# Second token tile's expert-input modulation moved from Vector to Scalar and GpSimd, in both MoE layers

A Trainium2 kernel in raw Bass, reviewed for correctness before it was run.

## The reference

~~~python
import jax, jax.numpy as jnp
from jax import lax
import numpy as np
D_MODEL = 1024
BATCH = 1
SEQ = 256
DEPTH = 2
GRID_W = 64
CTX_LEN = 256
NA_HEADS = 8
NA_HEAD_DIM = 64
NA_WIDTH = NA_HEADS * NA_HEAD_DIM
NA_KR_MAX = 8
NA_KC = 16
SC_WIDTH = D_MODEL - NA_WIDTH
SC_CONV_W = 3
IN_WIDTH = 3 * NA_WIDTH + 3 * SC_WIDTH
CONF_CONV_W = 31
N_EXPERTS = 16
N_GROUPS = 4
EXPERTS_PER_GROUP = N_EXPERTS // N_GROUPS
TOP_K = 2
EXPERT_FF = 512
N_EVEN = (DEPTH + 1) // 2
N_ODD = DEPTH // 2
EPS = 1e-6
kernel_name = "hybrid_natten_shortconv_conformer_grouped_moe_dit"
def rms_norm(x, g):
    xf = x.astype(jnp.float32)
    y = xf * lax.rsqrt(jnp.mean(xf * xf, axis=-1, keepdims=True) + EPS)
    return (y * g.astype(jnp.float32)).astype(x.dtype)
def layer_norm(x, g, b):
    xf = x.astype(jnp.float32)
    mu = jnp.mean(xf, axis=-1, keepdims=True)
    var = jnp.mean(jnp.square(xf - mu), axis=-1, keepdims=True)
    y = (xf - mu) * lax.rsqrt(var + EPS) * g.astype(jnp.float32) + b.astype(jnp.float32)
    return y.astype(x.dtype)
def modulate(h, shift, scale):
    return h * (1 + scale) + shift
def depthwise_conv(x, w):
    k, ch = w.shape
    return lax.conv_general_dilated(
        x, w[:, None, :].astype(x.dtype), window_strides=(1,),
        padding=[((k - 1) // 2, k // 2)],
        dimension_numbers=("NWC", "WIO", "NWC"), feature_group_count=ch)
def split_heads(t):
    return t.reshape(t.shape[0], t.shape[1], NA_HEADS, NA_HEAD_DIM)
def neighbourhood_attention(q, k, v, k_ctx, v_ctx, rpb):
    b, s, h, dh = q.shape
    rows = s // GRID_W
    kr = min(NA_KR_MAX, rows)
    scale = dh ** -0.5
    qg = q.reshape(b, rows, GRID_W, h, dh)
    kg = k.reshape(b, rows, GRID_W, h, dh)
    vg = v.reshape(b, rows, GRID_W, h, dh)
    cols = np.arange(GRID_W)
    col_start = np.clip(cols - NA_KC // 2, 0, GRID_W - NA_KC)
    col_idx = col_start[:, None] + np.arange(NA_KC)[None, :]
    dc = col_idx - cols[:, None] + (NA_KC - 1)
    rpb_c = rpb.astype(jnp.float32)[:, :, dc]
    def row_block(r):
        rs = jnp.clip(r - kr // 2, 0, rows - kr)
        q_r = lax.dynamic_index_in_dim(qg, r, axis=1, keepdims=False)
        k_rows = lax.dynamic_slice_in_dim(kg, rs, kr, axis=1)
        v_rows = lax.dynamic_slice_in_dim(vg, rs, kr, axis=1)
        k_nb = k_rows[:, :, col_idx]
        v_nb = v_rows[:, :, col_idx]
        dr = rs + jnp.arange(kr) - r + (NA_KR_MAX - 1)
        bias = jnp.transpose(rpb_c[:, dr], (0, 2, 1, 3))
        s_loc = jnp.einsum("bwhd,brwkhd->bhwrk", q_r, k_nb).astype(jnp.float32) * scale + bias[None]
        s_loc = s_loc.reshape(b, h, GRID_W, kr * NA_KC)
        s_ctx = jnp.einsum("bwhd,blhd->bhwl", q_r, k_ctx).astype(jnp.float32) * scale
        p = jax.nn.softmax(jnp.concatenate([s_loc, s_ctx], axis=-1), axis=-1).astype(v.dtype)
        p_loc = p[..., :kr * NA_KC].reshape(b, h, GRID_W, kr, NA_KC)
        p_ctx = p[..., kr * NA_KC:]
        return (jnp.einsum("bhwrk,brwkhd->bwhd", p_loc, v_nb)
                + jnp.einsum("bhwl,blhd->bwhd", p_ctx, v_ctx))
    out = lax.map(row_block, jnp.arange(rows))
    return jnp.transpose(out, (1, 0, 2, 3, 4)).reshape(b, s, h * dh)
def context_attention(q, k, v):
    b, l, h, dh = q.shape
    s = jnp.einsum("blhd,bmhd->bhlm", q, k).astype(jnp.float32) * dh ** -0.5
    p = jax.nn.softmax(s, axis=-1).astype(v.dtype)
    return jnp.einsum("bhlm,bmhd->blhd", p, v).reshape(b, l, h * dh)
SPLITS = [NA_WIDTH, 2 * NA_WIDTH, 3 * NA_WIDTH, 3 * NA_WIDTH + SC_WIDTH, 3 * NA_WIDTH + 2 * SC_WIDTH]
def even_mixer(hx, hc, w_in, rpb, conv_w, w_out, ctx_live):
    q, k, v, gb, gc, hb = jnp.split(hx @ w_in, SPLITS, axis=-1)
    if ctx_live:
        qc, k_c, v_c, gbc, gcc, hbc = jnp.split(hc @ w_in, SPLITS, axis=-1)
    else:
        k_c, v_c = jnp.split(hc @ w_in[:, NA_WIDTH:3 * NA_WIDTH], 2, axis=-1)
    k_c, v_c = split_heads(k_c), split_heads(v_c)
    a_x = neighbourhood_attention(split_heads(q), split_heads(k), split_heads(v), k_c, v_c, rpb)
    b_x = gb * depthwise_conv(gc * hb, conv_w)
    y_x = jnp.concatenate([a_x, b_x], axis=-1) @ w_out
    if not ctx_live:
        return y_x, None
    a_c = context_attention(split_heads(qc), k_c, v_c)
    b_c = gbc * depthwise_conv(gcc * hbc, conv_w)
    y_c = jnp.concatenate([a_c, b_c], axis=-1) @ w_out
    return y_x, y_c
def conformer_conv(h, pw1_w, pw1_b, dw_w, dw_b, ln_g, ln_b, pw2_w, pw2_b):
    a, g = jnp.split(h @ pw1_w + pw1_b, 2, axis=-1)
    u = a * jax.nn.sigmoid(g)
    u = depthwise_conv(u, dw_w) + dw_b
    u = jax.nn.silu(layer_norm(u, ln_g, ln_b))
    return u @ pw2_w + pw2_b
def route(t, router_w, router_b):
    n = t.shape[0]
    scores = jax.nn.sigmoid((t @ router_w).astype(jnp.float32))
    sel = (scores + router_b.astype(jnp.float32)).reshape(n, N_GROUPS, EXPERTS_PER_GROUP)
    grp_score = jnp.sum(lax.top_k(sel, TOP_K)[0], axis=-1)
    g_star = jnp.argmax(grp_score, axis=-1)
    in_grp = jnp.take_along_axis(sel, g_star[:, None, None], axis=1)[:, 0]
    _, loc = lax.top_k(in_grp, TOP_K)
    idx = g_star[:, None] * EXPERTS_PER_GROUP + loc
    w = jnp.take_along_axis(scores, idx, axis=-1)
    w = w / jnp.sum(w, axis=-1, keepdims=True)
    return jnp.sum(jax.nn.one_hot(idx, N_EXPERTS, dtype=jnp.float32) * w[..., None], axis=1)
def moe_ffn(h, router_w, router_b, w1, w3, w2):
    shape = h.shape
    t = h.reshape(-1, shape[-1])
    gates = route(t, router_w, router_b).astype(t.dtype)
    out = jnp.zeros_like(t)
    for e in range(N_EXPERTS):
        y = (jax.nn.silu(t @ w1[e]) * (t @ w3[e])) @ w2[e]
        out = out + gates[:, e:e + 1] * y
    return out.reshape(shape)
def setup_inputs(seed: int = 0) -> dict:
    key = jax.random.key(seed)
    ks = iter(jax.random.split(key, 32))
    nrm = lambda shape, s: jax.random.normal(next(ks), shape, jnp.float32) * s
    d = D_MODEL
    return {
        "x": nrm((BATCH, SEQ, d), 1.0),
        "c": nrm((BATCH, d), 1.0),
        "ctx": nrm((BATCH, CTX_LEN, d), 1.0),
        "c_ctx": nrm((d,), 1.0),
        "norm1_g": 1.0 + nrm((DEPTH, d), 0.02),
        "norm2_g": 1.0 + nrm((DEPTH, d), 0.02),
        "w_mod": nrm((DEPTH, d, 6 * d), 0.5 * d ** -0.5),
        "b_mod": nrm((DEPTH, 6 * d), 0.02),
        "na_w_in": nrm((N_EVEN, d, IN_WIDTH), d ** -0.5),
        "na_rpb": nrm((N_EVEN, NA_HEADS, 2 * NA_KR_MAX - 1, 2 * NA_KC - 1), 0.02),
        "sc_conv_w": nrm((N_EVEN, SC_CONV_W, SC_WIDTH), SC_CONV_W ** -0.5),
        "ab_w_out": nrm((N_EVEN, d, d), d ** -0.5),
        "cf_pw1_w": nrm((N_ODD, d, 2 * d), d ** -0.5),
        "cf_pw1_b": nrm((N_ODD, 2 * d), 0.02),
        "cf_dw_w": nrm((N_ODD, CONF_CONV_W, d), CONF_CONV_W ** -0.5),
        "cf_dw_b": nrm((N_ODD, d), 0.02),
        "cf_ln_g": 1.0 + nrm((N_ODD, d), 0.02),
        "cf_ln_b": nrm((N_ODD, d), 0.02),
        "cf_pw2_w": nrm((N_ODD, d, d), d ** -0.5),
        "cf_pw2_b": nrm((N_ODD, d), 0.02),
        "router_w": nrm((d, N_EXPERTS), d ** -0.5),
        "router_b": nrm((N_EXPERTS,), 0.01),
        "moe_w1": nrm((DEPTH, N_EXPERTS, d, EXPERT_FF), d ** -0.5),
        "moe_w3": nrm((DEPTH, N_EXPERTS, d, EXPERT_FF), d ** -0.5),
        "moe_w2": nrm((DEPTH, N_EXPERTS, EXPERT_FF, d), EXPERT_FF ** -0.5),
        "final_g": 1.0 + nrm((d,), 0.02),
    }
def reference(x, c, ctx, c_ctx, norm1_g, norm2_g, w_mod, b_mod, na_w_in, na_rpb, sc_conv_w,
              ab_w_out, cf_pw1_w, cf_pw1_b, cf_dw_w, cf_dw_b, cf_ln_g, cf_ln_b, cf_pw2_w,
              cf_pw2_b, router_w, router_b, moe_w1, moe_w3, moe_w2, final_g):
    silu_c = jax.nn.silu(c)
    silu_cc = jax.nn.silu(c_ctx)
    cs = ctx
    for i in range(DEPTH):
        j = i // 2
        even = i % 2 == 0
        ctx_live = any(m % 2 == 0 for m in range(i + 1, DEPTH))
        mx = (silu_c @ w_mod[i] + b_mod[i])[:, None, :]
        sh1, sc1, g1, sh2, sc2, g2 = jnp.split(mx, 6, axis=-1)
        hx = modulate(rms_norm(x, norm1_g[i]), sh1, sc1)
        if even or ctx_live:
            mc = silu_cc @ w_mod[i] + b_mod[i]
            csh1, csc1, cg1, csh2, csc2, cg2 = jnp.split(mc, 6, axis=-1)
            hc = modulate(rms_norm(cs, norm1_g[i]), csh1, csc1)
        if even:
            y_x, y_c = even_mixer(hx, hc, na_w_in[j], na_rpb[j], sc_conv_w[j], ab_w_out[j], ctx_live)
        else:
            conf = (cf_pw1_w[j], cf_pw1_b[j], cf_dw_w[j], cf_dw_b[j], cf_ln_g[j], cf_ln_b[j],
                    cf_pw2_w[j], cf_pw2_b[j])
            y_x = conformer_conv(hx, *conf)
            y_c = conformer_conv(hc, *conf) if ctx_live else None
        x = x + g1 * y_x
        x = x + g2 * moe_ffn(modulate(rms_norm(x, norm2_g[i]), sh2, sc2),
                             router_w, router_b, moe_w1[i], moe_w3[i], moe_w2[i])
        if ctx_live:
            cs = cs + cg1 * y_c
            cs = cs + cg2 * moe_ffn(modulate(rms_norm(cs, norm2_g[i]), csh2, csc2),
                                    router_w, router_b, moe_w1[i], moe_w3[i], moe_w2[i])
    return rms_norm(x, final_g)
_drawn_inputs = setup_inputs
def setup_inputs(seed=0):
    import zlib
    import numpy as np
    out = dict(_drawn_inputs(seed))
    spreads = {}
    factors = {'na_rpb': 64.0,
     'cf_pw1_b': 5.407,
     'cf_ln_g': 16.992,
     'cf_ln_b': 7.218,
     'cf_pw2_b': 13.894,
     'final_g': 8.093}
    for name, (base, spread) in spreads.items():
        noise = np.random.default_rng([zlib.crc32(name.encode()), seed]).standard_normal(out[name].shape)
        drawn = base * np.exp(spread * noise) if base else spread * noise
        out[name] = __import__('jax').numpy.asarray(drawn.astype(out[name].dtype))
    for name, factor in factors.items():
        out[name] = (out[name] * factor).astype(out[name].dtype)
    return out
~~~

## The kernel before

This version passed the check below.

Parts that the change does not touch are left out, as marked.

~~~python
from contextlib import ExitStack
from dataclasses import dataclass
import concourse.bass as bass
from concourse import mybir
F32 = mybir.dt.float32
F32R = mybir.dt.float32r
I32 = mybir.dt.int32
ALU = mybir.AluOpType
ACT = mybir.ActivationFunctionType
AX = mybir.AxisListType
P = 128
D = 1024
KC = D // P
SEQ = 256
CTX = 256
NT = SEQ // P
HALF = 512
GRID_W = 64
ROWS = SEQ // GRID_W
HEADS = 8
DH = 64
NA = HEADS * DH
KCOL = 16
SC = D - NA
TAPS = 31
PAD = (TAPS - 1) // 2
EXPERTS = 16
GROUPS = 4
PER_GROUP = EXPERTS // GROUPS
FF = 512
FC = FF // P
WIDE_ROW = 4 * P
EPS = 1e-6
UNIT = 1024
RAW = 8
SPL = 6
BLOCK = 256
DENSE = 2
RING = RAW + 2 * SPL
GATE1, SHIFT2, GAIN2, SPARE = 2, 3, 4, 5
LENT = tuple(RING + v for v in (SPARE, GATE1, GAIN2, SHIFT2))
MODS = 12
SUMMED = range(2, 5)
QUAD = 32
QW = D // 4
C_ID, C_TRI, C_ROW = 0, P, 2 * P
C_MASK = C_ROW + WIDE_ROW
C_PRIO = C_MASK + GRID_W
C_LOW = C_PRIO + GROUPS
C_OFF = C_LOW + PER_GROUP ** 2
C_STACK = C_OFF + PER_GROUP ** 2
C_KEY = C_STACK + QUAD
C_FULL = C_KEY + EXPERTS
C_N = C_FULL + EXPERTS
R_C, R_CC, R_G, R_B, R_CONV, R_PW1, R_DWB, R_LNG, R_LNB = 0, 8, 16, 24, 40, 52, 68, 76, 84
R_N = 92
R_EARLY = R_CONV
FIXED = (4, 8)
FIXED_KEY = (2.0 ** 17, 2.0 ** 16)
SHIFTS = 4
STEPS = (TAPS + SHIFTS - 1) // SHIFTS
REP = SEQ + SHIFTS * (STEPS - 1)
UPAD = SEQ + 32
BW, BY, BX, BT, BG = (0, 1), (2, 3), (4, 5), 6, 7
# ... lines 65 to 102 left out
FIRST = first_stream()
SECOND = second_stream()
SECOND_U = len(FIRST)
MOD_AT = [base + i for base, stream in ((0, FIRST), (SECOND_U, SECOND)) for i, u in enumerate(stream) if by_tensor(u)]
# ... lines 107 to 110 left out
LATE = tuple(u + RAW for u in range(len(FIRST) - 2 * RAW, len(FIRST) - RAW) if FIRST[u][0] == "w")[-2:]
W_IN = sum(u[0] == "w" and u[1] == "in" for u in FIRST)
W_FIRST = sum(u[0] == "w" for u in FIRST)
W_SECOND = sum(u[0] == "w" for u in SECOND)
SECOND_W = W_FIRST
SECOND_AT = [SECOND_U + i for i, u in enumerate(SECOND) if not by_tensor(u)]
SLOTS = 64
CAP = {"D": 2 * SLOTS, "S": SLOTS, "P": SLOTS // 2}
SUBS = {"D": ((0, 0), (0, 1)), "S": ((0, 0), (0, 1)), "P": ((0, 0), (0, 1), (1, 0), (1, 1))}
SPREAD_AT = {"D": (4, 6), "S": (4, 6), "P": (3, 5, 7, 9)}
# ... lines 121 to 173 left out
D_, S_, P_ = CAP["D"], CAP["S"], CAP["P"]
MAIN = Plan([[("S", 0, (0,), (1,))],
# ... lines 176 to 180 left out
OVER = Plan([[("D", S_, (0,))],
# ... lines 182 to 187 left out
TURNS = max(MAIN.n_turns, OVER.n_turns)
BATCH_MAX = max(MAIN.batch_n + OVER.batch_n)
N_UNITS = MAIN.n_units
def ring_plan():
# ... lines 192 to 198 left out
    def experts(L, raws, n_split):
        begin = [] if L else [(RING + SPARE, ("mods", 0, SPARE))]
        for n in range(n_split - SPL, n_split):
            begin += [(RAW + n % SPL, ("split", n)), (RAW + SPL + n % SPL, ("split", n))]
        begin += [(s, None) for s in raws]
        if L:
            begin.append((RING + SPARE, None))
        begin += [(s, ("mods", L, s - RING)) for s in LENT if s != RING + SPARE]
        for d, u in enumerate(MAIN.order):
            if d < len(begin):
# ... lines 209 to 221 left out
SLOT, BEFORE, FILLED, FILLS = ring_plan()
SPILL_RING = SPL
# ... lines 224 to 245 left out
def program(nc, x, c, ctx, c_ctx, norm1_g, norm2_g, w_mod, b_mod, na_w_in, na_rpb, sc_conv_w, ab_w_out,
            cf_pw1_w, cf_pw1_b, cf_dw_w, cf_dw_b, cf_ln_g, cf_ln_b, cf_pw2_w, cf_pw2_b, router_w, router_b,
            moe_w1, moe_w3, moe_w2, final_g, consts, bias_scratch, mod_scratch, out):
    with ExitStack() as stack:
        def sb(name, shape, dt=F32):
            return stack.enter_context(nc.sbuf_tensor(name, shape, dt))
        def sem(name):
            return stack.enter_context(nc.semaphore(name))
        ring_at = nc.sbuf_base + 31 & ~31
        sb("ring", [P, RING, UNIT])
        mods_at = nc.sbuf_base
        mods = sb("mods", [P, 6 * D])
        assert mods_at == ring_at + RING * UNIT * 4
        xres = sb("xres", [P, NT, D])
# ... lines 260 to 273 left out
        rb = sb("rb", [P, EXPERTS])
        stat = sb("stat", [P, 3, 4])
        flag = sb("flag", [P, 2, EXPERTS + 1], I32)
        pair = sb("pair", [P, KC, QUAD])
# ... lines 278 to 320 left out
        ytmp = at("ytmp", [P, 2, BLOCK], 30.5)
        gain = at("gain", [P, NT, D], 0)
        htok = at("htok", [P, NT, D], 39)
        pick = at("pick", [P, NT, TURNS, 2, SLOTS], 8, F32R)
        xg = at("xg", [P, 2, KC, BATCH_MAX], 27)
# ... lines 326 to 360 left out
        ps = stack.enter_context(nc.psum_tensor("ps", [P, 8, HALF], F32))
# ... lines 362 to 369 left out
        raw_in = {i: sem(f"raw_in{i}") for i in (*range(RING), *LENT)}
        w_rounded = sem("w_rounded")
        unit_done = sem("unit_done")
        tensor_unit = sem("tensor_unit")
        w_used = sem("w_used")
        mod_bias_in = sem("mod_bias_in")
        rows_clear = sem("rows_clear")
        mod_row = sem("mod_row")
        mod_summed = sem("mod_summed")
        mod_out = [sem("mod_out0"), sem("mod_out1")]
        mod_in = [sem(f"mod_in{i}") for i in range(4)]
        final_in = sem("final_in")
        ones_set = sem("ones_set")
        rows_T = sem("rows_T")
        cols_set = sem("cols_set")
        pair_set = sem("pair_set")
        x_normed = sem("x_normed")
        early_ctx = sem("early_ctx")
        xT_set = sem("xT_set")
        rows_copied = sem("rows_copied")
        early_cols = sem("early_cols")
        early_h = sem("early_h")
        early_rounded = sem("early_rounded")
        early_rest = sem("early_rest")
        squares = sem("squares")
        meansq = sem("meansq")
        root = sem("root")
        h_set = sem("h_set")
        h_T = sem("h_T")
        hT_rounded = sem("hT_rounded")
        hT_rest = sem("hT_rest")
        proj = sem("proj")
        proj_taken = sem("proj_taken")
        proj_vec = sem("proj_vec")
        b_set = sem("b_set")
        b_rounded = sem("b_rounded")
        rpb_set = sem("rpb_set")
        rpb_in = sem("rpb_in")
        rpb_out = sem("rpb_out")
        bias_in = [sem(f"bias_in{i}") for i in range(HEADS // 2)]
        bias_masked = sem("bias_masked")
        k_rounded = sem("k_rounded")
        k_rest = sem("k_rest")
        q_rest = sem("q_rest")
        scores = sem("scores")
        biased = sem("biased")
        exped = sem("exped")
        normed = sem("normed")
        prob_T = sem("prob_T")
        probT_set = sem("probT_set")
        attended = sem("attended")
        a_rounded = sem("a_rounded")
        a_rest = sem("a_rest")
        x_mixed = sem("x_mixed")
        vec = sem("vec")
        chosen = sem("chosen")
        ht_rounded = sem("ht_rounded")
# ... lines 427 to 464 left out
        }
        def dense(tile, n, h=None):
            return tile[:, n % SPL, :].rearrange("p (k n) -> p k n", k=KC // DENSE)
        def raw_unit(u):
            return raw[:, SLOT["dense", u], :]
        def unit_in(eng, u):
            eng.wait_ge(raw_in[SLOT["dense", u]], FILLED["dense", u])
        def mod_filled(eng, v):
            eng.wait_ge(mod_in[v % 4], 16 * sum(1 for i in range(2, v + 1) if i % 4 == v % 4 and i not in (5, 11)))
        def tile_done(eng, n):
# ... lines 475 to 478 left out
        def _(eng):
            def free(key):
# ... lines 481 to 483 left out
                if prior[0] == "mods":
                    L = prior[1]
# ... lines 486 to 491 left out
                    else:
                        eng.wait_ge(h_set, 4 * L + 2)
                    return
                if prior[0] == "split":
# ... lines 496 to 579 left out
            eng.wait_ge(out_done, 16 * NT)
        @block.gpsimd
        def _(eng):
            nc.gpsimd.memset(ones[:], 1.0).then_inc(ones_set, 1)
            nc.gpsimd.memset(rpbt[:], 0.0).then_inc(rpb_set, 1)
            nc.gpsimd.memset(pair[:], 0.0).then_inc(rows_clear, 1)
            nc.gpsimd.memset(bmr[:], 0.0).then_inc(rows_clear, 1)
            nc.gpsimd.memset(gnr[:], 0.0).then_inc(rows_clear, 1)
            nc.gpsimd.memset(rw[:], 0.0).then_inc(rows_clear, 1)
            eng.wait_ge(rows_clear, 4)
            def quads(tile):
                return tile[0:P:QUAD]
            eng.dma_start(quads(bmr[:, 0:4, :]), b_mod[0, 2 * D:6 * D].rearrange("(v q n) -> q v n", v=4, q=4)) \
               .then_inc(mod_bias_in, 16)
# ... lines 594 to 617 left out
                                      ap=[[P - 1, GRID_W], [GRID_W * P, ROWS], [1, GRID_W]])
                        dst = bias[half * GRID_W:(half + 1) * GRID_W, h, t, :].rearrange("p (r c) -> p r c", r=ROWS)
                        eng.dma_start(dst, src).then_inc(bias_in[h // 2], 16)
            eng.dma_start(cst[:, P:], consts[:, P:]).then_inc(small_in, 16)
            eng.dma_start(rw[:, :, 0:EXPERTS], router_w.rearrange("(k p) n -> p k n", p=P)).then_inc(small_in, 16)
            eng.dma_start(rb[:], router_b.partition_broadcast(P)).then_inc(small_in, 16)
            eng.wait_ge(rpb_out, 16)
            for h in range(HEADS):
                load_bias(h)
            for v in range(2, 5):
                mod_move(v)
            eng.wait_ge(scores, 2 * HEADS)
            for v in range(2, 5):
                mod_fill(v, mods[:, v * D:(v + 1) * D])
            taps = dwsort[:].rearrange("j (g s c) -> j s g c", s=SHIFTS, c=QUAD)
            whole = TAPS // SHIFTS * SHIFTS
            by_step = cf_dw_w[0, 0:whole, :].rearrange("(j s) (g c) -> j s g c", s=SHIFTS, c=QUAD)
            by_tap = cf_dw_w[0].rearrange("t (g c) -> t g c", c=QUAD)
            for shift in range(SHIFTS):
                eng.dma_start(taps[0:STEPS - 1, shift], by_step[:, shift]).then_inc(taps_in, 16)
                tap = min(whole + shift, TAPS - 1)
                eng.dma_start(taps[STEPS - 1:STEPS, shift], by_tap[tap:tap + 1]).then_inc(taps_in, 16)
            mod_move(5)
            eng.dma_start(quads(bmr[:]), b_mod[1].rearrange("(v q n) -> q v n", v=6, q=4)).then_inc(mod_bias_in, 16)
            gate_fill(5)
            mod_move(6)
            def mod_next(v):
                mod_fill(v, mods[:, (v - 6) * D:(v - 5) * D])
            eng.wait_ge(h_set, 2)
            mod_move(7)
            mod_next(6)
            mod_next(7)
            eng.wait_ge(h_T, 13)
            eng.dma_start(pbB[:], cf_pw2_b[0].partition_broadcast(P)).then_inc(pw2b_in, 16)
            mod_move(8)
            mod_next(8)
            for ch in range(KC):
                eng.wait_ge(gate_set, ch + 1)
                if ch >= 3:
                    eng.wait_ge(diag_used, ch - 2)
                for s in range(SHIFTS // 2, SHIFTS):
                    for g in range(SHIFTS):
                        eng.dma_start(urep[s * QUAD:(s + 1) * QUAD, ch % 3, g, :],
                                      uT[g * QUAD:(g + 1) * QUAD, ch, s:s + REP]).then_inc(rep_soft[ch % 3], 16)
            mod_move(9)
            mod_next(9)
            mod_move(10)
            mod_next(10)
            mod_move(11)
            gate_fill(11)
            eng.wait_ge(h_set, 4)
            eng.dma_start(mods[:, 0:D], final_g.partition_broadcast(P)).then_inc(final_in, 16)
            eng.wait_ge(final_in, 16)
            eng.wait_ge(mod_bias_in, 16 * 5)
        @block.scalar
        def _(eng):
            A = nc.scalar
            def round_dense(u, n):
                unit_in(eng, u)
                if n >= SPL:
                    eng.wait_ge(w_used, n - SPL + 1)
                A.copy(whi[:, n % SPL, :], raw_unit(u)).then_inc(w_rounded, 1)
            def table(f):
                A.activation(stat[:, 2, 3:4], ones[:, 0:1], f)
            def norm(n, srcs, dsts, ready=lambda i: None):
                for i, (s, d) in enumerate(zip(srcs, dsts)):
                    ready(i)
                    A.activation(d, s, ACT.Square, accum_out=stat[:, 0, i:i + 1]).then_inc(squares, 1)
                eng.wait_ge(meansq, n)
                A.activation(stat[:, 2, 0:len(srcs)], stat[:, 1, 0:len(srcs)], ACT.Sqrt).then_inc(root, 1)
            dense_units = [u for u, unit in enumerate(FIRST) if unit[0] == "w"]
            left = list(enumerate(dense_units))
            def round_upto(k):
                while left and left[0][0] < k:
                    n, u = left.pop(0)
                    round_dense(u, n)
            eng.dma_start(early[R_C:R_C + 8, :], c.rearrange("a (k p) -> (a k) p", p=P)).then_inc(early_in, 16)
            eng.dma_start(early[R_CC:R_CC + 8, :], c_ctx.rearrange("(k p) -> k p", p=P)).then_inc(early_in, 16)
            eng.dma_start(ident, consts[:, C_ID:C_ID + P]).then_inc(consts_in, 16)
            eng.dma_start(early[R_G:R_G + 8, :], norm1_g[0].rearrange("(k p) -> k p", p=P)).then_inc(early_in, 16)
            eng.dma_start(early[R_B:R_B + 16, :], b_mod[0, 0:2 * D].rearrange("(k p) -> k p", p=P)).then_inc(early_in, 16)
# ... lines 699 to 717 left out
            for t in range(NT):
                A.activation(hx[:, t, :], xres[:, t, :], ACT.Square, accum_out=stat[:, 0, t:t + 1]).then_inc(squares, 1)
            eng.wait_ge(meansq, 1)
            A.activation(stat[:, 2, 0:2], stat[:, 1, 0:2], ACT.Sqrt).then_inc(root, 1)
            eng.wait_ge(ctx_in, 16)
            for t in range(NT):
                A.activation(hc[:, t, :], ctxt[:, t, :], ACT.Square, accum_out=stat[:, 0, 2 + t:3 + t]).then_inc(squares, 1)
            eng.wait_ge(meansq, 2)
            A.activation(stat[:, 2, 2:4], stat[:, 1, 2:4], ACT.Sqrt).then_inc(root, 1)
            for n in range(8):
                i, t, a = n // 4, n // 2 % 2, n % 2
# ... lines 729 to 753 left out
            for n in range(8):
                blk, tile = n // 4, n % 4
                tile_done(eng, 4 + n)
                A.copy(vv[:, tile, blk * BLOCK:(blk + 1) * BLOCK], ps[:, n % 4, 0:BLOCK]).then_inc(proj_taken, 1)
                if n % 4 == 3:
                    round_upto(10 + 2 * (blk + 1))
# ... lines 760 to 796 left out
                    A.copy(probT[:, m % 4], ps[:, m % 2, :].rearrange("p (k n) -> p k n", k=4)).then_inc(probT_set, 1)
                if n >= 2 and (n - 2) % 4 == 3:
                    hp = (n - 2) // 4
                    eng.wait_ge(attended, 2 * (hp + 1))
                    A.copy(catHi[:, hp, :], ps[:, 2 + hp % 2, 0:SEQ]).then_inc(a_rounded, 1)
            round_upto(len(dense_units))
            def experts(L):
                table(ACT.Sqrt)
                for t in range(NT):
                    eng.wait_ge(x_mixed, 8 * L + 7 + t)
                    A.activation(junk[L][:, t], xres[:, t], ACT.Square, accum_out=stat[:, 0, t:t + 1]).then_inc(squares, 1)
                    if L == 0 and t == 0:
                        eng.wait_ge(rows_T, 3)
                        A.copy(wq[:].rearrange("p k t -> p (k t)"), ps[:, 4, 0:D // QUAD * STEPS]).then_inc(cols_set, 1)
                def turned(t, a):
                    eng.wait_ge(h_T, 8 + 8 * L + 2 * t + a + 1)
                    A.copy(hTr[:, 4 * a:4 * a + 4, t * P:(t + 1) * P],
                           ps[:, 2 * t + a, :].rearrange("p (k n) -> p k n", k=4)).then_inc(hTr_set, 1)
                turned(0, 0)
                eng.wait_ge(meansq, 3 + 2 * L)
                A.activation(stat[:, 2, 0:NT], stat[:, 1, 0:NT], ACT.Sqrt).then_inc(root, 1)
                turned(0, 1)
                table(ACT.Sigmoid)
                for t in range(NT):
                    eng.wait_ge(route_pe, 5 * L + t + 1)
                    A.copy(part[:, t, :], ps[:, PART_BANKS[t], 0:P]).then_inc(route_act, 1)
                eng.wait_ge(logits_set, 2 * L + 2)
                A.activation(rt[:, 0], rt[:, 8], ACT.Sigmoid).then_inc(route_act, 1)
                for t in range(NT):
                    eng.wait_ge(h_set, 4 * L + t + 1)
                    A.copy(hthi[:, t, :], htok[:, t, :]).then_inc(ht_rounded, 1)
                def run(p):
                    plan = p.plan
                    taken = [0]
                    def gathered(b, k0, ks, bank):
                        taken[0] += 1
                        n = plan.batch_n[b]
                        p.wait(eng, "g_made", taken[0])
                        A.copy(xg[:, b % 2, k0:k0 + ks, 0:n], ps[:, bank, 0:ks * n].rearrange("p (k n) -> p k n", k=ks)) \
                         .then_inc(p.sem("g_taken"), 1)
                    def spread_copy(m, a):
                        taken[0] += 1
                        p.wait(eng, "g_made", taken[0])
                        A.copy(spread[:, m % 2, a, :], ps[:, BG, 0:SEQ]).then_inc(p.sem("g_taken"), 1)
                    def silu_of(m):
                        it = plan.items[m]
                        p.wait(eng, "used", plan.at[m, "w3", 3, len(it.places) - 1] + 1)
                        for a in range(it.turns):
                            A.activation(silu[:, a, :], ps[:, BW[a], 0:2 * P], ACT.Silu).then_inc(p.sem("silu_set"), 1)
                    def hidT_copy(m):
                        it = plan.items[m]
                        n = it.turns
                        p.wait(eng, "hid_T", it.turn + n)
                        A.copy(hidT[:, 0:n, :], ps[:, BT, 0:n * 2 * P].rearrange("p (a c) -> p a c", a=n)).then_inc(p.sem("hidT_set"), n)
                    def y_round(m):
                        it = plan.items[m]
                        for a in range(it.turns):
# ... lines 854 to 915 left out
            conv_out(7)
            A.activation(stat[:, 2, 2:3], stat[:, 0, 0:1], ACT.Sqrt)
            eng.wait_ge(centred, 1)
            A.activation(rB[:], vB[:], ACT.Sqrt).then_inc(root, 1)
            A.activation(stat[:, 2, 3:4], stat[:, 0, 0:1], ACT.Silu)
            for q in range(4):
                eng.wait_ge(centred, 2 + q)
# ... lines 923 to 933 left out
        def _(eng):
            V = nc.vector
# ... lines 936 to 982 left out
                    eng.wait_ge(tensor_unit, KC * (v + 1 - len(SUMMED)))
                eng.wait_ge(mod_bias_in, 16 * (4 if v < 6 else 5))
                if v >= 4:
                    eng.wait_ge(mod_out[v % 2], 16 * (v // 2 - 1))
                row = mrow[:, v % 2, :]
                sums = V.tensor_tensor(row, ps[:, bank, 0:QW], bmr[:, (v - 2) % 4 if v < 6 else v - 6, :], ALU.add)
                if v in GAINS:
                    link(sums)
                    sums = V.scalar_tensor_tensor(out=row, in0=row, scalar=1.0, in1=gnr[:, GAINS.index(v), :], op0=ALU.add, op1=ALU.mult)
                sums.then_inc(mod_row, 1)
            def mean_eps(n, count):
                eng.wait_ge(squares, n)
                V.tensor_scalar(stat[:, 1, 0:count], stat[:, 0, 0:count], 1.0 / D, EPS, ALU.mult, ALU.add).then_inc(meansq, 1)
            def inv_root(n, count):
                eng.wait_ge(root, n)
                link(V.reciprocal(stat[:, 0, 0:count], stat[:, 2, 0:count]))
            def gained(dst, t, gain):
                link(V.tensor_tensor(dst[:, t, :], xres[:, t, :], gain, ALU.mult))
            def gained_tokens(t):
                V.tensor_tensor(gain[:, t, :], xres[:, t, :], gain2, ALU.mult).then_inc(gained_set, 1)
            def shift_step(L, i):
                eng.wait_ge(shift_pe, 3 * L + i + 1)
                if i == 0:
                    V.tensor_copy(shcol[:], ps[:, SHIFT_BANK, 0:2 * P].rearrange("p (h q r) -> p h q r", h=2, q=4)[:, :, :, 0]).then_inc(shift_vec, 1)
                elif i == 1:
                    V.tensor_copy(shrow[L][:], ps[:, SHIFT_BANK, 2 * P:2 * P + 1].broadcast_to([P, P])).then_inc(shift_vec, 1)
                else:
                    V.tensor_copy(shlog[:], ps[:, SHIFT_BANK, 3 * P:3 * P + EXPERTS]).then_inc(shift_vec, 1)
            def modulated_by_step(t):
                def natural(tile):
                    return tile.rearrange("p (f k) -> p f k", k=KC)
                V.scalar_tensor_tensor(out=htok[:, t, :].rearrange("p (k f) -> p f k", k=KC), in0=natural(gain[:, t, :]),
                                       scalar=stat[:, 0, t:t + 1], in1=natural(mods[:, 3 * D:4 * D]),
                                       op0=ALU.mult, op1=ALU.add).then_inc(h_set, 1)
            def modulated(dst, t, shift):
                V.scalar_tensor_tensor(out=dst[:, t, :], in0=dst[:, t, :], scalar=stat[:, 0, t:t + 1], in1=shift,
                                       op0=ALU.mult, op1=ALU.add).then_inc(h_set, 1)
            def scaled(src, dst, t, i):
                V.tensor_scalar(dst[:, t, :], src[:, t, :], stat[:, 0, i:i + 1], None, ALU.mult).then_inc(x_normed, 1)
            mean_eps(2, 2)
            inv_root(1, 2)
            scaled(xres, hx, 0, 0)
            eng.wait_ge(squares, 4)
            V.tensor_scalar(stat[:, 1, 2:4], stat[:, 0, 2:4], 1.0 / D, EPS, ALU.mult, ALU.add).then_inc(meansq, 1)
            scaled(xres, hx, 1, 1)
            eng.wait_ge(root, 2)
            link(V.reciprocal(stat[:, 0, 2:4], stat[:, 2, 2:4]))
            scaled(ctxt, hc, 0, 2)
            scaled(ctxt, hc, 1, 3)
            eng.wait_ge(cols_set, 2)
            eng.wait_ge(early_cols, 2)
            two = [P, 2 * KC, 2]
            for b in range(2):
                half = ps[:, 2, 2 * b * P:2 * (b + 1) * P].rearrange("p (h q r) -> p q h r", h=2, q=4)[:, :, :, 0:2]
                link(V.tensor_tensor(smod[:, b * KC:(b + 1) * KC, :].rearrange("p (q h) s -> p q h s", h=2), half,
                                     cols[:, R_B + b * KC:R_B + (b + 1) * KC].rearrange("p (q h) -> p q h", h=2).unsqueeze(3)
                                     .broadcast_to([P, 4, 2, 2]), ALU.add))
            V.scalar_tensor_tensor(out=smod[:, KC:2 * KC, :], in0=smod[:, KC:2 * KC, :], scalar=1.0,
                                   in1=cols[:, R_G:R_G + KC].unsqueeze(2).broadcast_to([P, KC, 2]), op0=ALU.add, op1=ALU.mult) \
             .then_inc(early_cols, 1)
            eng.wait_ge(early_cols, 3)
# ... lines 1044 to 1126 left out
            def mix(n, base, gate, tmp, extra=None):
# ... lines 1128 to 1133 left out
                    src = tmp[:, n % 2, :]
                link(V.tensor_tensor(tmp[:, n % 2, :], src, gate[:, cols_], ALU.mult))
                V.tensor_tensor(xres[:, t, cols_], xres[:, t, cols_], tmp[:, n % 2, :], ALU.add).then_inc(x_mixed, 1)
            g1 = mods[:, 2 * D:3 * D]
            mod_filled(eng, 2)
            gain2 = mods[:, 4 * D:5 * D]
            for n in range(8):
                if n == 2:
                    upto(32)
                mix(n, PROJ["out"], g1, ytmp)
                if n == 0:
                    mod_sum(5)
                if n == 5:
                    mod_sum(6)
                if n == 6:
                    mod_filled(eng, 4)
                    eng.wait_ge(x_mixed, 7)
                    gained_tokens(0)
            def experts(L):
                eng.wait_ge(x_mixed, 8 * (L + 1))
                gained_tokens(1)
                mean_eps([6, 10][L], 2)
                inv_root([3, 6][L], 2)
                for a in range(2):
                    eng.wait_ge(h_T, 8 + 8 * L + 2 + a + 1)
                    V.tensor_copy(hTr[:, 4 * a:4 * a + 4, P:2 * P], ps[:, 2 + a, :].rearrange("p (k n) -> p k n", k=4)).then_inc(hTr_vec, 1)
                mod_filled(eng, 6 * L + 3)
                eng.wait_ge(gained_set, 2 * L + 2)
                modulated_by_step(0)
                eng.wait_ge(route_pe, 5 * L + 3)
                eng.wait_ge(shift_vec, 3 * L + 3)
                for t in range(NT):
                    V.scalar_tensor_tensor(out=rt[:, 8, t, :], in0=ps[:, 0, t * EXPERTS:(t + 1) * EXPERTS], scalar=stat[:, 0, t:t + 1],
                                           in1=shlog[:], op0=ALU.mult, op1=ALU.add).then_inc(logits_set, 1)
                (SCO, SEL, PAIR, GRP, EQ, W4, ONE, RANK, T1, GSEL, GATE, POS, RR, T2) = range(14)
                def r(i, n=EXPERTS):
                    return rt[:, i, :, 0:n]
                def grp(i):
                    return rt[:, i].rearrange("p t (g e) -> p t g e", e=PER_GROUP)
                def by_pair(tile):
                    return tile.rearrange("p n (i j) -> p n i j", i=PER_GROUP)
                sco = r(SCO)
                eng.wait_ge(route_act, 3 * L + 3)
                eng.wait_ge(small_in, 48)
                link(V.tensor_tensor(r(SEL), sco, rb[:].unsqueeze(1).broadcast_to([P, NT, EXPERTS]), ALU.add))
                sel = rt[:, SEL].rearrange("p t (g e) -> p (t g) e", e=PER_GROUP)
                full = [P, NT * GROUPS, PER_GROUP, PER_GROUP]
                s_i = sel.unsqueeze(3).broadcast_to(full)
                s_j = sel.unsqueeze(2).broadcast_to(full)
                q0, q1 = pairs[:, 0], pairs[:, 1]
                wide = [P, NT * GROUPS, PER_GROUP ** 2]
                off = cst[:, C_OFF:C_OFF + PER_GROUP ** 2].unsqueeze(1).broadcast_to(wide)
                low = cst[:, C_LOW:C_LOW + PER_GROUP ** 2].unsqueeze(1).broadcast_to(wide)
                gsc = rt[:, RANK].rearrange("p t n -> p (t n)")[:, 0:NT * GROUPS].rearrange("p (t g) -> p t g", t=NT)
                prio = cst[:, C_PRIO:C_PRIO + GROUPS].unsqueeze(1).broadcast_to([P, NT, GROUPS])
                link(V.tensor_tensor(by_pair(q0), s_i, s_j, ALU.add))
                link(V.tensor_tensor(q0, q0, off, ALU.add))
                link(V.tensor_reduce(rt[:, RANK].rearrange("p t n -> p (t n)")[:, 0:NT * GROUPS], q0, AX.X, ALU.max))
                link(V.tensor_reduce(r(EQ, 1), gsc, AX.X, ALU.max))
                link(V.tensor_tensor(r(W4, GROUPS), gsc, r(EQ, 1).broadcast_to([P, NT, GROUPS]), ALU.is_equal))
                link(V.tensor_tensor(r(W4, GROUPS), r(W4, GROUPS), prio, ALU.mult))
                link(V.tensor_reduce(r(EQ, 1), r(W4, GROUPS), AX.X, ALU.max))
                link(V.tensor_tensor(r(ONE, GROUPS), r(W4, GROUPS), r(EQ, 1).broadcast_to([P, NT, GROUPS]), ALU.is_equal))
                link(V.tensor_tensor(by_pair(q1), s_j, s_i, ALU.is_ge))
                link(V.tensor_tensor(q1, q1, low, ALU.mult))
                link(V.tensor_tensor(by_pair(q0), s_j, s_i, ALU.is_gt))
                link(V.tensor_tensor(q0, q0, q1, ALU.max))
                link(V.tensor_reduce(rt[:, T1].rearrange("p t (g e) -> p (t g) e", e=PER_GROUP), by_pair(q0), AX.X, ALU.add))
                link(V.tensor_scalar(r(GSEL), r(T1), 1.5, None, ALU.is_lt))
                one_b = rt[:, ONE, :, 0:GROUPS].unsqueeze(3).broadcast_to([P, NT, GROUPS, PER_GROUP])
                V.tensor_tensor(grp(GSEL), grp(GSEL), one_b, ALU.mult).then_inc(chosen, 1)
                modulated_by_step(1)
                eng.wait_ge(chosen, L + 1)
                eng.wait_ge(route_pe, 5 * L + 4)
                cnt = ps[:, BT, 0:2 * EXPERTS]
                key, rank = rt[:, RR, 0, :], rt[:, RR, 1, :]
                square = [P, EXPERTS, EXPERTS]
                both = [P, NT, EXPERTS, EXPERTS]
                number = cst[:, C_ROW:C_ROW + EXPERTS]
                link(V.scalar_tensor_tensor(out=r(POS), in0=cnt.rearrange("p (t n) -> p t n", t=NT), scalar=1.0,
                                            in1=r(GSEL), op0=ALU.add, op1=ALU.mult))
                def mark(p, i, of, half):
                    m, n = p.plan.marks[i]
                    it = p.plan.items[m]
                    cap = CAP[it.kind]
                    turns = it.turns * n
                    first = C_ROW + 1 + it.first
                    slot_no = cst[:, first:first + cap]
                    place = it.places[0]
                    if it.kind == "P":
                        dst = pick[:, :, it.turn, half, :].rearrange("p t (x c) -> p t x c", c=cap)
                        slot_no = slot_no.unsqueeze(1)
                        at_ = of[:, :, place:place + 2]
                    else:
                        dst = pick[:, :, it.turn:it.turn + turns, half, :]
                        slot_no = slot_no.rearrange("p (a c) -> p a c", c=SLOTS)
                        at_ = of[:, :, place:place + n] if of is wps else of[:, :, FIXED[0]:2 * FIXED[1] - FIXED[0]:FIXED[1] - FIXED[0]]
                    shape = list(dst.shape)
                    V.tensor_tensor(dst, slot_no.unsqueeze(1).broadcast_to(shape), at_.unsqueeze(3).broadcast_to(shape), ALU.is_equal) \
                     .then_inc(p.sem("picked"), 1)
# ... lines 1234 to 1252 left out
                for t in range(NT):
                    eng.wait_ge(ht_rounded, 2 * L + t + 1)
                    V.tensor_tensor(htlo[:, t, :], htok[:, t, :], hthi[:, t, :], ALU.subtract).then_inc(ht_rest, 1)
                mark_from(main_pass(L), 0, 1)
                def behind_first():
# ... lines 1258 to 1325 left out
            def rest_second(k):
                while second and second[0][1] - SECOND_W < k:
                    u, n = second.pop(0)
                    rest_dense(u, n)
            mod_filled(eng, 7)
            gained(fh, 0, mods[:, D:2 * D])
            mean_eps(8, 2)
            gained(fh, 1, mods[:, D:2 * D])
            inv_root(4, 2)
            mod_filled(eng, 6)
            for t in range(NT):
                modulated(fh, t, mods[:, 0:D])
            for t in range(NT):
                rest_second(t + 1)
# ... lines 1340 to 1388 left out
            eng.wait_ge(pw2b_in, 16)
            mod_filled(eng, 8)
            for n in range(8):
                if n == 2:
                    rest_second(W_SECOND)
                mix(n, PROJ["pw2"], mods[:, 2 * D:3 * D], ytmp2, pbB)
                if n in (0, 2, 4):
                    shift_step(1, n // 2)
                if n == 1:
                    mod_sum(10)
                if n == 6:
                    mod_filled(eng, 10)
                    eng.wait_ge(x_mixed, 15)
                    gained_tokens(0)
# ... lines 1403 to 1406 left out
            for t in range(NT):
                V.scalar_tensor_tensor(out=fh[:, t, :], in0=xres[:, t, :], scalar=stat[:, 0, t:t + 1], in1=mods[:, 0:D],
                                       op0=ALU.mult, op1=ALU.mult).then_inc(out_set, 1)
        @block.tensor
        def _(eng):
            T = nc.tensor
# ... lines 1413 to 1476 left out
            def wpart(n0, k, part, c0, width):
                tile = (whi, wlo)[part]
                return dense(tile, n0 + k // 4)[:, k % 4, c0:c0 + width]
            def finish(ins, last):
                ins.then_inc(w_used if last else proj, 1)
# ... lines 1482 to 1667 left out
            def experts(L):
                limit = len(FIRST) if L == 0 else len(FIRST) + len(SECOND)
                def turned(t):
                    eng.wait_ge(gained_set, 2 * L + t + 1)
                    for a in range(2):
                        for k in range(4):
                            ins = T.transpose(ps[:, 2 * t + a, k * P:(k + 1) * P],
                                              gain[:, t, (4 * a + k) * P:(4 * a + k + 1) * P], ident)
                        ins.then_inc(h_T, 1)
                def logit_parts(t):
# ... lines 1678 to 1713 left out
                def run(p):
# ... lines 1715 to 1722 left out
                    def gather(b, k0, ks, bank):
                        n, first, turns = plan.batch_n[b], plan.batches[b][0].turn, plan.batch_n[b] // SLOTS
                        bank_free(bank)
                        for k in range(k0, k0 + ks):
                            dst = ps[:, bank, (k - k0) * n:(k - k0 + 1) * n].rearrange("p (a c) -> p a c", c=SLOTS)
                            for t in range(NT):
                                sel = pick[:, t, first:first + turns, 0, :]
                                if b == 0 and p.i == 0:
                                    ins = T.matmul(dst, htok[:, t, k * P:(k + 1) * P], sel.bitcast(F32), start=(t == 0), stop=(t == NT - 1))
                                    continue
                                T.matmul(dst, hthi[:, t, k * P:(k + 1) * P], sel, start=(t == 0), stop=False)
# ... lines 1734 to 1777 left out
                    def first_two(m):
                        it = plan.items[m]
                        off = it.slot - plan.batches[it.batch][0].slot
                        tile = xg[:, it.batch % 2]
                        width = SLOTS // len(it.places)
                        for s in range(8):
# ... lines 1784 to 1793 left out
                            for kk in range(2):
                                k = 2 * q + kk
                                for a in range(it.turns):
                                    for half in range(2):
                                        for x, u in enumerate(units):
                                            lo = half * SLOTS + x * width
                                            w0 = kk * FF + half * 2 * P
                                            o = off + a * SLOTS + x * width
                                            ins = T.matmul(ps[lo:lo + width, BW[a], c0:c0 + 2 * P], tile[:, k, o:o + width],
                                                           raw[:, p.slot(u), w0:w0 + 2 * P],
                                                           start=(q == 0 and kk == 0), stop=(q == 3 and kk == 1))
# ... lines 1805 to 1828 left out
                    p.wait(eng, "picked", plan.picked[0])
                    eng.wait_ge(h_set, 4 * L + 2)
                    gather(0, 0, 4, BG)
                    ready[0] = gather(0, 4, 4, BT)
# ... lines 1833 to 1861 left out
            for t in range(NT):
                eng.wait_ge(h_set, 2 + t + 1)
                for a in range(2):
                    for k in range(4):
# ... lines 1866 to 1868 left out
            def wpart2(n0, k, part, c0, width):
                tile = (whi, wlo)[part]
                return dense(tile, n0 + k // 4)[:, k % 4, c0:c0 + width]
            def conv(ch):
                for copied in (rep_in, rep_soft):
# ... lines 1874 to 1945 left out
PART_BANKS = (BG, BT)
SHIFT_BANK = 6
WARM = (14, 16)
GAINS = (4, 7, 10)
SUM_AFTER = {13: 2, 21: 3}
MASK_AT = {8: (0, 1, 2), 9: (3, 4), 10: (5,), 12: (6,), 14: (7,)}
def mod_bank(v):
    return 6 + v % 2 if v < 7 else BX[v % 2]
OUT_BANKS = [4, 5, 2, 3, 0, 1, 2, 3]
PROJ = {"out": 28, "pw1": 36, "pw2": 36 + 16}
# ... lines 1956 to 1967 left out
TILE_END = tile_ends()
_INS = ["x", "c", "ctx", "c_ctx", "norm1_g", "norm2_g", "w_mod", "b_mod", "na_w_in", "na_rpb", "sc_conv_w", "ab_w_out",
        "cf_pw1_w", "cf_pw1_b", "cf_dw_w", "cf_dw_b", "cf_ln_g", "cf_ln_b", "cf_pw2_w", "cf_pw2_b", "router_w",
        "router_b", "moe_w1", "moe_w3", "moe_w2", "final_g"]
def shape_constants():
# ... lines 1973 to 1980 left out
    k[:, C_MASK:C_MASK + GRID_W] = np.tile(np.where(inside, 0.0, -1e30), (2, 1))
# ... lines 1982 to 1990 left out
    k[:, C_STACK:C_STACK + QUAD] = np.tile(np.eye(QUAD), (P // QUAD, 1))
# ... lines 1992 to 1994 left out
def kernel(**inputs):
# ... lines 1996 to 2000 left out
    for name in _INS:
        a = np.ascontiguousarray(inputs[name])
        arrays[f"in_{name}"] = a
        args.append(nc.dram_tensor(f"in_{name}", a.shape, mybir.dt.from_np(a.dtype), kind="ExternalInput").ap())
    arrays["in_consts"] = shape_constants()
    args.append(nc.dram_tensor("in_consts", [P, C_N], F32, kind="ExternalInput").ap())
    args.append(nc.dram_tensor("bias_scratch", [HEADS * 7, GRID_W, P], F32, kind="Internal").ap())
    args.append(nc.dram_tensor("mod_scratch", [MODS, D], F32, kind="Internal").ap())
    args.append(nc.dram_tensor("out_0", [1, SEQ, D], F32, kind="ExternalOutput").ap())
# ... lines 2010 to 2013 left out
~~~

## The change

The normalised and modulated expert input `htok` for the second token tile was one fused Vector instruction in the middle of the routing chain. The change takes it off Vector. Scalar multiplies `gain[:, 1, :]` in place by the reciprocal root in `stat[:, 0, 1:2]`, and GpSimd adds the shift row from `mods` and writes `htok[:, 1, :]` in the permuted layout. A new semaphore `second_scaled` links the two engines, and GpSimd now gives the second `h_set` increment of each layer, so Vector can go straight on to the counts.

~~~diff
--- before.py
+++ after.py
@@ -394,8 +394,9 @@
         squares = sem("squares")
         meansq = sem("meansq")
         root = sem("root")
         h_set = sem("h_set")
+        second_scaled = sem("second_scaled")
         h_T = sem("h_T")
         hT_rounded = sem("hT_rounded")
         hT_rest = sem("hT_rest")
         proj = sem("proj")
@@ -642,8 +643,16 @@
             gate_fill(5)
             mod_move(6)
             def mod_next(v):
                 mod_fill(v, mods[:, (v - 6) * D:(v - 5) * D])
+            def second_tokens(L):
+                def natural(tile):
+                    return tile.rearrange("p (f k) -> p f k", k=KC)
+                eng.wait_ge(second_scaled, L + 1)
+                mod_filled(eng, 6 * L + 3)
+                nc.gpsimd.tensor_tensor(htok[:, 1, :].rearrange("p (k f) -> p f k", k=KC), natural(gain[:, 1, :]),
+                                        natural(mods[:, 3 * D:4 * D]), ALU.add).then_inc(h_set, 1)
+            second_tokens(0)
             eng.wait_ge(h_set, 2)
             mod_move(7)
             mod_next(6)
             mod_next(7)
@@ -666,8 +675,9 @@
             mod_move(11)
             gate_fill(11)
             eng.wait_ge(h_set, 4)
             eng.dma_start(mods[:, 0:D], final_g.partition_broadcast(P)).then_inc(final_in, 16)
+            second_tokens(1)
             eng.wait_ge(final_in, 16)
             eng.wait_ge(mod_bias_in, 16 * 5)
         @block.scalar
         def _(eng):
@@ -821,8 +831,10 @@
                     eng.wait_ge(route_pe, 5 * L + t + 1)
                     A.copy(part[:, t, :], ps[:, PART_BANKS[t], 0:P]).then_inc(route_act, 1)
                 eng.wait_ge(logits_set, 2 * L + 2)
                 A.activation(rt[:, 0], rt[:, 8], ACT.Sigmoid).then_inc(route_act, 1)
+                eng.wait_ge(h_set, 4 * L + 1)
+                A.mul(gain[:, 1, :], gain[:, 1, :], stat[:, 0, 1:2]).then_inc(second_scaled, 1)
                 for t in range(NT):
                     eng.wait_ge(h_set, 4 * L + t + 1)
                     A.copy(hthi[:, t, :], htok[:, t, :]).then_inc(ht_rounded, 1)
                 def run(p):
@@ -1007,13 +1019,13 @@
                 elif i == 1:
                     V.tensor_copy(shrow[L][:], ps[:, SHIFT_BANK, 2 * P:2 * P + 1].broadcast_to([P, P])).then_inc(shift_vec, 1)
                 else:
                     V.tensor_copy(shlog[:], ps[:, SHIFT_BANK, 3 * P:3 * P + EXPERTS]).then_inc(shift_vec, 1)
-            def modulated_by_step(t):
+            def modulated_by_step():
                 def natural(tile):
                     return tile.rearrange("p (f k) -> p f k", k=KC)
-                V.scalar_tensor_tensor(out=htok[:, t, :].rearrange("p (k f) -> p f k", k=KC), in0=natural(gain[:, t, :]),
-                                       scalar=stat[:, 0, t:t + 1], in1=natural(mods[:, 3 * D:4 * D]),
+                V.scalar_tensor_tensor(out=htok[:, 0, :].rearrange("p (k f) -> p f k", k=KC), in0=natural(gain[:, 0, :]),
+                                       scalar=stat[:, 0, 0:1], in1=natural(mods[:, 3 * D:4 * D]),
                                        op0=ALU.mult, op1=ALU.add).then_inc(h_set, 1)
             def modulated(dst, t, shift):
                 V.scalar_tensor_tensor(out=dst[:, t, :], in0=dst[:, t, :], scalar=stat[:, 0, t:t + 1], in1=shift,
                                        op0=ALU.mult, op1=ALU.add).then_inc(h_set, 1)
@@ -1158,9 +1170,9 @@
                     eng.wait_ge(h_T, 8 + 8 * L + 2 + a + 1)
                     V.tensor_copy(hTr[:, 4 * a:4 * a + 4, P:2 * P], ps[:, 2 + a, :].rearrange("p (k n) -> p k n", k=4)).then_inc(hTr_vec, 1)
                 mod_filled(eng, 6 * L + 3)
                 eng.wait_ge(gained_set, 2 * L + 2)
-                modulated_by_step(0)
+                modulated_by_step()
                 eng.wait_ge(route_pe, 5 * L + 3)
                 eng.wait_ge(shift_vec, 3 * L + 3)
                 for t in range(NT):
                     V.scalar_tensor_tensor(out=rt[:, 8, t, :], in0=ps[:, 0, t * EXPERTS:(t + 1) * EXPERTS], scalar=stat[:, 0, t:t + 1],
@@ -1201,9 +1213,8 @@
                 link(V.tensor_reduce(rt[:, T1].rearrange("p t (g e) -> p (t g) e", e=PER_GROUP), by_pair(q0), AX.X, ALU.add))
                 link(V.tensor_scalar(r(GSEL), r(T1), 1.5, None, ALU.is_lt))
                 one_b = rt[:, ONE, :, 0:GROUPS].unsqueeze(3).broadcast_to([P, NT, GROUPS, PER_GROUP])
                 V.tensor_tensor(grp(GSEL), grp(GSEL), one_b, ALU.mult).then_inc(chosen, 1)
-                modulated_by_step(1)
                 eng.wait_ge(chosen, L + 1)
                 eng.wait_ge(route_pe, 5 * L + 4)
                 cnt = ps[:, BT, 0:2 * EXPERTS]
                 key, rank = rt[:, RR, 0, :], rt[:, RR, 1, :]
~~~

## The check

The check is the build for the chip, then a run in the instruction-level simulator with its race detector on. The run must end, and the outputs must be finite and agree with the reference within bounds. The ways it can end:

A. it passes
B. a data race: two accesses to the same memory (SBUF, PSUM or DRAM) that nothing orders, a PSUM bank conflict among them
C. a semaphore race: a wait that different increments can meet, or an increment or clear that is not ordered with a wait and can change what the wait sees
D. deadlock or hang: instructions wait on each other for ever, whether the build finds the cycle, the simulator stops, or the run times out
E. NaN or inf turns up in an output or on the way
F. wrong values: finite, but they differ from the reference by more than the check allows
G. a read of memory that was never written or still holds another tile's data, or an access out of bounds
H. the build refuses the kernel: no space, an operand or instruction that the hardware rules do not allow, or a check of the builder such as low-precision accumulation
I. the chip stops the program with an error

## The review, before the run

**Progress of the GpSimd queue, layer 1 (least trusted).**
- `second_tokens(1)` stands near the end of the queue, after `mod_move(11)`, `gate_fill(11)` and the `final_g` load.
- `mod_move(11)` must wait for the `mod_row` increment of `mod_sum(11)` on Vector.
- The `mod_row` count and the alternating `mrow[:, v % 2, :]` force `mod_sum(11)` after `mod_sum(10)`, which runs at `n == 1` of the pw2 mix.
- The rest of that mix loop is visible and has no `mod_sum(11)`. The four hidden lines after it must hold the `experts(1)` call, the final norm and the `final_in` wait.
- On Tensor, `limit` for L = 1 is `len(FIRST) + len(SECOND)`, so the last modulation units seem to run inside `experts(1)`. Rows 7 and 11 share bank `BX[1]`, which fits one common `mod_sum` inside `experts(L)`.

In the visible part of Vector's `experts`, no `mod_sum` comes before the `POS` computation. It therefore sits either in the short ranking section or after the `htlo` loop, for example in `behind_first`. The second is likelier, because row 11, the `g2` gate, is needed only once there is expert output.

In that case the waits close a cycle:
1. Vector waits `ht_rounded >= 4` before `htlo[:, 1]`.
2. Scalar's second `hthi` copy waits `h_set >= 6`.
3. The sixth `h_set` increment is now GpSimd's add in `second_tokens(1)`.
4. GpSimd is held in `mod_move(11)`, which needs `mod_sum(11)`, which Vector issues after step 1.

Before the change, step 3 was Vector's own instruction, ahead of `htlo`, so a late GpSimd queue did no harm. Only a `mod_sum(11)` in the hidden ranking lines avoids the cycle.

**Layer 0.** `second_tokens(0)` follows `mod_move(6)`. `mod_sum(6)` runs at `n == 5` of the earlier mix, and `mod_move(7)` comes after the new code. The add also precedes GpSimd's own `wait_ge(h_set, 2)`. This is safe unless the hidden `gate_fill(5)` waits on the expert phase.

**Counts.** `h_set` goes 1 (Vector), 2 (GpSimd), 3 and 4 (Vector, `fh`), 5 (Vector), 6 (GpSimd). GpSimd's increment follows Vector's through Scalar's `wait_ge(h_set, 4 * L + 1)` and `second_scaled`. Vector's third follows the second through `ht_rounded`. `second_scaled` has one increment per layer against waits for 1 and 2. No semaphore race appears.

**`gain[:, 1, :]`.**
- The in-place write must follow the Tensor transposes of tile 1. Vector waits `h_T` through `8 + 8L + 4` before the logits, and Scalar waits `logits_set >= 2L + 2`. Ordered.
- The producer is covered by Vector's `wait_ge(gained_set, 2 * L + 2)` before the first `h_set` increment.
- A hidden tile aliasing offsets 4 to 8, written by Vector's ranking code with no wait, would now race GpSimd. None is visible.

**`stat[:, 0, 1:2]`.** The reciprocal is linked before `modulated_by_step()`. The next overwrite is Scalar's own accumulator, after it has waited for `h_set >= 4L + 2`. Safe.

**`mods[:, 3D:4D]`.** `mod_filled` resolves to `mod_in[3] >= 16` for v = 3 and `mod_in[1] >= 16` for v = 9, since 5 is excluded. Refills and the lent ring slot wait on `h_set` at `4L + 2`, which still covers both readers. Safe.

**`htok[:, 1, :]`.** Scalar's rounding, Tensor's gather and Vector's `htlo` all wait directly or transitively for `h_set >= 4L + 2`. Safe.

**Operands and numerics.** All operands are fp32 in SBUF, so GpSimd touches no PSUM. The out and input views have the same shape, `[P, 128, 8]`. The Trainium skill, "ScalarE: Activation LUTs", gives a per-partition scale operand applied in fp32. A multiply then an add matches the old fused form within the bounds, and routing does not read `htok`.

Chances: A 0.34, B 0.07, C 0.03, D 0.50, E 0.01, F 0.02, G 0.01, H 0.02, I 0.00.

Forecast: D.

## The result

The version deadlocked.

~~~text
DeadlockException: Deadlock detected!
simulate(): machine quiescent with 52 timeline(s) still parked — deadlock:
  core 0 I-13656: parked on DeviceAcquire { device: Engine { engine: PE, component: WAIT_STAGE }, role: OTHER, parts: DeviceParts { mask: 65535, mode: 0 } }
  core 0 I-13656: parked on SemWait { wait: SyncWait { sync_type: semaphore, id: 161, ant_name: Some("h_set"), wait_mode: sem_ge_imm, wait_value: Some(6), wait_reg: None }, receive_overhead_ns: 29 }
  core 0 I-13657: parked on DeviceAcquire { device: Engine { engine: PE, component: WAIT_STAGE }, role: OTHER, parts: DeviceParts { mask: 65535, mode: 0 } }
  core 0 I-13658: parked on DeviceAcquire { device: Engine { engine: PE, component: WAIT_STAGE }, role: OTHER, parts: DeviceParts { mask: 65535, mode: 0 } }
  core 0 I-13659: parked on DeviceAcquire { device: Engine { engine: PE, component: WAIT_STAGE }, role: OTHER, parts: DeviceParts { mask: 65535, mode: 0 } }
  core 0 I-13660: parked on DeviceAcquire { device: Engine { engine: PE, component: WAIT_STAGE }, role: OTHER, parts: DeviceParts { mask: 65535, mode: 0 } }
  core 0 I-13661: parked on DeviceAcquire { device: Engine { engine: PE, component: WAIT_STAGE }, role: OTHER, parts: DeviceParts { mask: 65535, mode: 0 } }
  core 0 I-13662: parked on DeviceAcquire { device: Engine { engine: PE, component: WAIT_STAGE }, role: OTHER, parts: DeviceParts { mask: 65535, mode: 0 } }
  core 0 I-13663: parked on DeviceAcquire { device: Engine { engine: PE, component: WAIT_STAGE }, role: OTHER, parts: DeviceParts { mask: 65535, mode: 0 } }
  core 0 I-13664: parked on DeviceAcquire { device: Engine { engine: PE, component: ISSUE_QUEUE }, role: OTHER, parts: DeviceParts { mask: 65535, mode: 0 } }
  core 0 I-17202: parked on SemWait { wait: SyncWait { sync_type: semaphore, id: 161, ant_name: Some("h_set"), wait_mode: sem_ge_imm, wait_value: Some(6), wait_reg: None }, receive_overhead_ns: 0 }
  core 0 I-17441: parked on DeviceAcquire { device: Engine { engine: Activation, component: WAIT_STAGE }, role: OTHER, parts: DeviceParts { mask: 65535, mode: 0 } }
  core 0 I-4485: parked on SemWait { wait: SyncWait { sync_type: semaphore, id: 137, ant_name: Some("mod_row"), wait_mode: sem_ge_imm, wait_value: Some(10), wait_reg: None }, receive_overhead_ns: 8 }
  core 0 I-5390: parked on SemWait { wait: SyncWait { sync_type: semaphore, id: 161, ant_name: Some("h_set"), wait_mode: sem_ge_imm, wait_value: Some(6), wait_reg: None }, receive_overhead_ns: 8 }
[cut]
~~~

## The repair

A later version passed the same check. Against the failing version:

~~~diff
--- before.py
+++ after.py
@@ -666,23 +666,23 @@
                     eng.wait_ge(diag_used, ch - 2)
                 for s in range(SHIFTS // 2, SHIFTS):
                     for g in range(SHIFTS):
                         eng.dma_start(urep[s * QUAD:(s + 1) * QUAD, ch % 3, g, :],
                                       uT[g * QUAD:(g + 1) * QUAD, ch, s:s + REP]).then_inc(rep_soft[ch % 3], 16)
             mod_move(9)
             mod_next(9)
             mod_move(10)
             mod_next(10)
+            second_tokens(1)
             mod_move(11)
             gate_fill(11)
             eng.wait_ge(h_set, 4)
             eng.dma_start(mods[:, 0:D], final_g.partition_broadcast(P)).then_inc(final_in, 16)
-            second_tokens(1)
             eng.wait_ge(final_in, 16)
             eng.wait_ge(mod_bias_in, 16 * 5)
         @block.scalar
         def _(eng):
             A = nc.scalar
             def round_dense(u, n):
                 unit_in(eng, u)
                 if n >= SPL:
                     eng.wait_ge(w_used, n - SPL + 1)
~~~

## Which parts matter

Each of these was run through the same check:

- only the part of the repair at lines 675 to 675 (from `mod_move(11)`) of the failing version: read memory that it had not written, or went out of bounds ("RuntimeError: Attempt to read data for sbuf tensor gain_85 (id: 62) accessed memory that's potentially conflicting with /   - hthi_89 (line 287, ")
- only the part of the repair at lines 679 to 679 (from `second_tokens(1)`) of the failing version: deadlocked, as before

## Why

**Code order on GpSimd, layer 1.** Near its end the failing version's queue has `mod_move(10)`, `mod_next(10)`, `mod_move(11)`, `gate_fill(11)`, `eng.wait_ge(h_set, 4)`, the `final_g` load, then `second_tokens(1)`. The queue runs in order, so the add in `second_tokens(1)` cannot issue until `mod_move(11)` has passed.

**The holder.** `mod_sum` is called for rows 2 to 11. Each call ends in one `sums.then_inc(mod_row, 1)`, so the tenth increment belongs to row 11. The tool shows an instruction parked on `mod_row` with `wait_value: Some(10)`. The dump names no engine for it. The printed calls to `mod_move` are all on GpSimd, so this is taken to be `mod_move(11)`.

**The waiters.** `h_set` gets four increments by the end of `fh`. Vector's `modulated_by_step()` gives the fifth. The sixth is now GpSimd's add, placed after the parked wait. Three `SemWait` lines show `h_set` with value 6.
- One is on PE and matches Tensor's `eng.wait_ge(h_set, 4 * L + 2)`.
- One fits Scalar's `eng.wait_ge(h_set, 4 * L + t + 1)` at t = 1, before the second `hthi` copy.
- The third may be the lent-slot wait in `free`. The dump does not say.

**The cycle.** Row 11's sum lies, directly or through other engines, behind the sixth `h_set`. The sixth `h_set` lies behind `mod_move(11)`, which waits for row 11's sum. In the version before, the sixth increment was Vector's own `modulated_by_step(1)`, ahead of `htlo`, so a GpSimd queue held in `mod_move(11)` could not hold up that increment.

**The repair.** The inserted `second_tokens(1)`, between `mod_next(10)` and `mod_move(11)`, breaks the cycle. Its own waits there are for `second_scaled` and row 9. `mod_sum(10)`, which the last move before it needs, runs in the pw2 mix, ahead of `experts(1)`. The later `mod_move(11)` does not hold up `mod_sum(11)`. That sum waits for `mod_out[1]` at 16 × (11 // 2 − 1) = 64, which is the four moves 3, 5, 7 and 9. This is a cure: a real dependency has been put in a possible order.

**The partial runs.** Deleting only the late call deadlocked. That version has no sixth increment at all, so it says nothing about the placement.

Inserting only the early call gave an out-of-place read of `gain_85` conflicting with `hthi_89`. The early call stands where it does in the passing version, so the offending read is taken to be the leftover late call, after `hthi` had taken over storage shared with `gain`. On that reading GpSimd had passed `mod_move(11)` to reach it. So supplying the sixth `h_set` early is what lets row 11 be summed. The deletion therefore cures a second fault, which exists only while both calls are present.

**Not settled.** The dump is cut and shows no Vector wait, and the line that calls `mod_sum(11)` is left out. Row 11 may be held by Vector behind `ht_rounded`, by Tensor behind its own `h_set` wait, or by a ring fill. `second_tokens(0)`, the Scalar multiply and the Vector edits are unchanged by the repair and are not at fault.

## On a chip

Yes: the waits form a cycle of semaphores that nothing outside them can raise, so a chip would hang too and the run would end in a timeout. This rests on the code's wait order, on the dump and on the Trainium skill, "Debugging Trainium Hangs", which lists an unsatisfiable set of semaphore waits as a cause of hangs. It was not run on a chip.

## The review in hindsight

The forecast was right. The step that decided it was reading where `second_tokens(1)` stands in GpSimd's in-order queue and asking what `mod_move(11)` in front of it needs. The review then saw that the sixth `h_set` increment had left Vector for a queue that waits on Vector.

One point was looser than it could have been. The cycle was drawn only through Vector's `ht_rounded >= 4`. The same review noted Tensor's gather behind `h_set >= 4L + 2` but used it only to show, rightly, that `htok` is ordered, and noted that the last modulation units seem to run inside `experts(1)`. Together those give a possible second way to close the loop, and PE is indeed among the parked engines. The cut dump does not say which way closed it.

Under `gain[:, 1, :]` the review looked for aliasing with Vector's ranking tiles and wrote "None is visible". A partial run shows that `gain` shares storage with `hthi`. Where `hthi` is placed is not printed, so this is no fault of reading. The existing `h_set` wait before the second copy orders that pair in the repaired version.

## What to carry to other kernels

When work moves to another engine, its completion increment inherits every wait already queued ahead of it there. List those waits, and for each ask whether it can be met without the increment that has just been moved. Count the semaphore by producer, so that a parked value names the missing call. When such a call is moved earlier, remove the old one: a second run may read storage that has since been given to another tile.
